# A change to a kernel

A Trainium2 kernel in raw Bass. Each change is traced through the code before it is run; then its result is given, and at the end why.

## The inputs

From the reference program:

~~~python
D_MODEL = 1024
BATCH = 1
SEQ = 1024
DEPTH = 1
HEAD_DIM = 64
NSA_HEADS = D_MODEL // (2 * HEAD_DIM)
FOX_HEADS = D_MODEL // (2 * HEAD_DIM)
NSA_KV_HEADS = max(1, NSA_HEADS // 4)
NSA_HPG = NSA_HEADS // NSA_KV_HEADS
NSA_WIDTH = NSA_HEADS * HEAD_DIM
FOX_WIDTH = FOX_HEADS * HEAD_DIM
MIX_WIDTH = NSA_WIDTH + FOX_WIDTH
KV_WIDTH = NSA_KV_HEADS * HEAD_DIM
CMP_BLOCK = 32
CMP_STRIDE = 16
CMP_HIDDEN = 2 * HEAD_DIM
SEL_BLOCK = 64
N_SELECT = 16
WINDOW = 512
NSA_Q_BLOCK = 64
FOX_Q_BLOCK = 128
ROPE_THETA = 500000.0
ROPE_DIM = HEAD_DIM // 4
N_GROUPS = 4
EXPERTS_PER_GROUP = 4
N_EXPERTS = N_GROUPS * EXPERTS_PER_GROUP
TOP_K_IN_GROUP = 2
D_EXPERT = D_MODEL // 2
PLE_DIM = 256
EPS = 1e-6
NEG_INF = -1e30
FORCE_BONUS = 1e4
IN_SPLITS = (NSA_WIDTH, KV_WIDTH, KV_WIDTH, KV_WIDTH, KV_WIDTH, KV_WIDTH, KV_WIDTH,
             3 * NSA_HEADS, FOX_WIDTH, FOX_WIDTH, FOX_WIDTH, FOX_HEADS)
IN_COLS = sum(IN_SPLITS)
kernel_name = 'hymba_nsa_fox_hmoe_layer'
~~~

The reference program's inputs, by name, type and shape:

~~~text
x: float32 [1, 1024, 1024]
p: float32 [1, 1, 1024, 256]
positions: int32 [1, 1024]
g_mix: float32 [1, 1024]
w_in: float32 [1, 1024, 2848]
b_nsa_gate: float32 [1, 24]
b_forget: float32 [1, 8]
pe_cmp_k: float32 [1, 32, 64]
w_cmp_k1: float32 [1, 2048, 128]
w_cmp_k2: float32 [1, 128, 64]
pe_cmp_v: float32 [1, 32, 64]
w_cmp_v1: float32 [1, 2048, 128]
w_cmp_v2: float32 [1, 128, 64]
beta_nsa: float32 [1, 512]
beta_fox: float32 [1, 512]
w_out: float32 [1, 1024, 1024]
g_ffn: float32 [1, 1024]
w_group: float32 [1, 1024, 4]
b_group: float32 [1, 4]
w_router: float32 [1, 1024, 16]
b_router: float32 [1, 16]
w_gate_e: float32 [1, 16, 1024, 512]
w_up_e: float32 [1, 16, 1024, 512]
w_down_e: float32 [1, 16, 512, 1024]
g_ple: float32 [1, 1024]
w_ple_gate: float32 [1, 1024, 1024]
b_ple_gate: float32 [1, 1024]
w_ple_proj: float32 [1, 256, 1024]
g_final: float32 [1024]
~~~

## The kernel

This version passes the check below. Parts that the changes do not touch are left out, as marked.

~~~python
import itertools
from contextlib import ExitStack
import numpy as np
import concourse.bass as bass
from concourse import mybir
F32 = mybir.dt.float32
F32R = mybir.dt.float32r
BF16 = mybir.dt.bfloat16
I32 = mybir.dt.int32
U32 = mybir.dt.uint32
ALU = mybir.AluOpType
ACT = mybir.ActivationFunctionType
X = mybir.AxisListType.X
P = 128
D = 1024
S = 1024
KD = D // P
# ... lines 18 to 28 left out
FE = D // 2
# ... lines 30 to 42 left out
K_ID, K_ROT, K_LT, K_ONE, K_DIAG, K_FAR, K_CMP = 0, 128, 256, 384, 512, 640, 768
K_FREQ = K_CMP + NT * P
K_ISROPE, K_NOROPE, K_VALID, K_PRI, K_TILE, K_COLS = (
    K_FREQ + 1, K_FREQ + 2, K_FREQ + 3, K_FREQ + 4, K_FREQ + 8, K_FREQ + 8 + 32)
K_TOK = K_COLS
K_IOTA = K_TOK + NT
K_ROW = K_IOTA + P
K_SIGN = K_ROW + 4
K_COLS = K_SIGN + 1
HV = HD + 1
R_MIN, R_CUM = HD, HD + 3
def constants():
    c = np.zeros((P, K_COLS), np.float32)
    a = np.arange(P)
    c[:, K_ID:K_ID + P] = np.eye(P)
# ... lines 58 to 65 left out
    c[:, K_DIAG:K_DIAG + P] = np.where(a[None, :] <= a[:, None], 0.0, -NEG)
# ... lines 67 to 88 left out
    def __init__(self, sem, base=0):
        self.sem, self.base, self.n = sem, base, 0
# ... lines 91 to 99 left out
def wait_alone(eng, sem, value, passed):
    eng.wait_ge(sem, value)
    eng.sem_inc(passed, 1)
class Scope:
    def __init__(self, nc, name):
        self.nc, self.name, self.ctx, self.sems = nc, name, ExitStack(), []
    def __enter__(self):
        self.ctx.__enter__()
        return self
    def __exit__(self, *a):
        if self.sems:
            self.nc.all_engine_barrier()
            self.nc.clear_and_free_semaphores(self.sems)
            self.nc.all_engine_barrier()
        return self.ctx.__exit__(*a)
    def sb(self, name, shape, dt=F32):
        return self.ctx.enter_context(self.nc.sbuf_tensor(f"{self.name}_{name}", shape, dt))
    def ps(self, name, shape, dt=F32):
        return self.ctx.enter_context(self.nc.psum_tensor(f"{self.name}_{name}", shape, dt))
    def sem(self, name):
        self.sems.append(self.nc.alloc_semaphore(f"{self.name}_{name}"))
        return self.sems[-1]
    def block(self):
        return self.nc.Block()
def stage_project(nc, a, K, T):
    PI = float(np.pi)
# ... lines 126 to 133 stand in the diff
        w_raw = sc.sb("w_raw", [P, 2, KD, P])
        w_hi = sc.sb("w_hi", [P, 2, KD, P], F32R)
# ... lines 136 to 142 stand in the diff
        v_raw = K["o"][:, 2:5, :].rearrange("p a n -> p (a n)")[:, 0:KD * VW].rearrange("p (k n) -> p k n", k=KD)
# ... lines 144 to 149 stand in the diff
        v_lo = sc.sb("v_lo", [P, KD, VW], F32R)
        ps_x = sc.ps("ps_x", [P, 2, 512])
        ps_w = sc.ps("ps_w", [P, 2, 512])
        ps_b = sc.ps("ps_b", [P, 512])
        ps_k = sc.ps("ps_k", [P, 512])
        PAIRS = CMP_BLOCK // 2
        N_WIN = S // CMP_STRIDE + 1
        HW = S // 2 + PAIRS
        JP = CMP_STRIDE // 2
        win = [K["o"][:, 2:5, :].rearrange("p a n -> p (a n)")[:, kv * GROUPS * HW:(kv + 1) * GROUPS * HW].rearrange(
            "p (g j n) -> p g j n", g=GROUPS, j=JP) for kv in range(2)]
        tokT = K["tokT"].rearrange("p a (h j n) -> p a h j n", h=2, j=JP)
        w1 = [K["o"][:, n:n + 2, :].rearrange("p a n -> p (a n)").rearrange("p (m n) -> p m n", n=P) for n in (5, 0)]
        at = 0
        def small(parts, cols):
            nonlocal at
            at += cols
            return K["o"][0:parts, 7, at - cols:at]
        pe_rows = small(PAIRS, 4 * HD).rearrange("p (a n) -> p a n", a=2)
        hid = small(P, 256).rearrange("p (a n) -> p a n", a=4)
        w2 = small(P, 2 * HD).rearrange("p (a n) -> p a n", a=2)
        kc, kc_turn = small(P, 64), small(P, 64)
        kc_dup = small(P, GROUPS * 64).rearrange("p (a n) -> p a n", a=GROUPS)
        bg, bias, bf = small(P, 3 * NH), small(P, 2), small(NH, 1)
        fT, fe, cum, ones = (K["o"][0:NH, n, :] for n in (5, 6, 0, 1))
        cum_hi, cum_lo = (t[0:NH, 0].rearrange("p k n -> p (k n)") for t in (w_hi, w_lo))
        ps_f = ps_x[0:NH].rearrange("p a n -> p (a n)")
        def hid_of(kv):
            return ps_x[:, kv, 0:GROUPS * N_WIN].rearrange("p (g n) -> p g n", g=GROUPS)
        x_in = [sc.sem(f"x_in{i}") for i in range(XR)]
        gain_in, normed, scaled, turned, up_hi, up_lo, own_act, own_dve = (
            sc.sem(n) for n in ("gain_in", "normed", "scaled", "turned", "up_hi", "up_lo", "own_act", "own_dve"))
        squared = sc.sem("squared")
# ... lines 183 to 188 stand in the diff
            sc.sem(n) for n in ("split_hi", "split_lo", "product", "evac", "rot_clear", "rot_in"))
        roped = sc.sem("roped")
        stored = T["stored"]
        v_in = sc.sem("v_in")
        (pe_in, w1_in, w2_in, bias_in, win_in, pe_turned, pe_copied, hid_made, bias_copied, hid_sig, hid_act, k_made,
         v_made, k_copied, k_rotated, k_roped, dup_in, f_turned, fe_made, f_exp, f_ln, gate_added, g_exp, cum_made,
         cum_out, own_cmp) = (
            sc.sem(n) for n in ("pe_in", "w1_in", "w2_in", "bias_in", "win_in", "pe_turned", "pe_copied", "hid_made",
                                "bias_copied", "hid_sig", "hid_act", "k_made", "v_made", "k_copied", "k_rotated",
                                "k_roped", "dup_in", "f_turned", "fe_made", "f_exp", "f_ln", "gate_added", "g_exp",
                                "cum_made", "cum_out", "own_cmp"))
        vs_hi, vs_lo, v_product, v_evac = (sc.sem(n) for n in ("vs_hi", "vs_lo", "v_product", "v_evac"))
        x_d = a["x"].rearrange("b (t p) d -> (b t) p d", p=P)
        w_d = a["w_in"].rearrange("l (k p) n -> (l p) k n", p=P)
        FIXED = [(C_KC, None, False), (C_VC, None, False)] + [(C_Q + P * j, j, True) for j in range(4)] + [
            (C_KS, 6, True), (C_KW, 7, True)]
        NFIX = len(FIXED)
        def stores_before(n):
            return sum(1 for m in range(n % 2, n, 2) if FIXED[m][1] is not None)
        def rope_nth(n):
            return sum(1 for m in range(n) if FIXED[m][2])
        VP = 4
        VK = KD // VP
        VCH = [[(C_VS, 128), (C_VW, 128), (C_GATE, 24), (C_F, 8)], [(C_VB, 256)], [(C_VB + 256, 256)]]
        with sc.block() as block:
            @block.sync
            def _(sp):
# ... lines 216 to 236 stand in the diff
                for n in range(2, NFIX):
                    sp.wait_ge(split_hi, n - 1)
                    sp.wait_ge(split_lo, n - 1)
                    c = FIXED[n][0]
                    sp.dma_start(w_raw[:, n % 2, :, :], w_d[:, :, c:c + P]).then_inc(w_in_[n % 2], 16)
                with sp.Fori(0, NFIX // 2) as i:
                    for s in range(2):
                        sp.wait_ge(split_hi, i * 2 + (NFIX + s - 1))
                        sp.wait_ge(split_lo, i * 2 + (NFIX + s - 1))
                        sp.dma_start(w_raw[:, s, :, :],
                                     w_d[:, :, bass.ds(i * (2 * P) + (C_QB + s * P), P)]).then_inc(w_in_[s], 16)
                sp.wait_ge(hid_made, 2)
                for n, cols in enumerate(VCH):
                    if n:
                        sp.wait_ge(vs_hi, VP * n)
                        sp.wait_ge(vs_lo, VP * n)
                    o = 0
                    for c, w in cols:
                        sp.dma_start(v_raw[:, :, o:o + w], w_d[:, :, c:c + w]).then_inc(v_in, 16)
                        o += w
                    if n == 0:
                        sp.wait_ge(k_roped, 1)
                        for g in range(GROUPS):
                            for half in range(2):
                                sp.dma_start(kc_dup[half * HD:(half + 1) * HD, g, :],
                                             kc[g * HD:(g + 1) * HD, :]).then_inc(dup_in, 16)
# ... lines 263 to 267 left out
            def _(pool):
# ... lines 269 to 278 left out
                pool.dma_start(w2[:, 1, :], a["w_cmp_v2"][0]).then_inc(w2_in, 16)
                pool.dma_start(bf, a["b_forget"].rearrange("l h -> h l")).then_inc(bias_in, 16)
                pool.dma_start(bg, a["b_nsa_gate"].to_broadcast((P, 3 * NH))).then_inc(bias_in, 16)
                pool.wait_ge(evac, 4)
                for kv in range(2):
                    for g in range(GROUPS):
                        for h in range(2):
                            pool.dma_start(win[kv][h * HD:(h + 1) * HD, g, :, 0:S // CMP_STRIDE],
                                           tokT[g * HD:(g + 1) * HD, kv, h]).then_inc(win_in, 16)
                pool.wait_ge(win_in, 128)
                pool.dma_start(w1[1], w1_d[1]).then_inc(w1_in, 16)
                for n, (_, row, rope) in enumerate(FIXED):
                    if row is None:
                        continue
                    if rope:
                        pool.wait_ge(roped, rope_nth(n) + 1)
                    pool.dma_start(T["feat"][row], feat[:, n % 2, :]).then_inc(stored[n % 2], 16)
                with pool.Fori(0, NFIX // 2) as i:
                    for s in range(2):
                        pool.wait_ge(evac, i * 4 + (2 * NFIX + 2 * s + 2))
                        pool.dma_start(T["feat"][bass.ds(i * 2 + (NFIX + s), 1)].rearrange("a p n -> p (a n)"),
                                       feat[:, s, :]).then_inc(stored[s], 16)
                for s in range(2):
                    pool.wait_ge(stored[s], 16 * (stores_before(NFIX + s) + NFIX // 2))
            @block.scalar
            def _(act):
                def norm(t):
# ... lines 306 to 312 stand in the diff
                def early_out(n, h):
                    act.wait_ge(product, 2 * h + n + 1)
                    w = S // CMP_STRIDE // 2
# ... lines 316 to 321 stand in the diff
                        norm(t + 1)
                    for h in range(2):
                        act.wait_ge(turned, 2 * t + h + 1)
                        nc.scalar.activation(hT_hi[:, 4 * h:4 * h + 4, t * P:(t + 1) * P],
                                             ps_x[:, h, :].rearrange("p (k n) -> p k n", k=4),
                                             ACT.Copy).then_inc(up_hi, 1)
                    if t in (1, 3):
                        s = t // 2
                        act.wait_ge(w_in_[s], 16)
                        nc.scalar.activation(w_hi[:, s], w_raw[:, s], ACT.Copy).then_inc(split_hi, 1)
                    if t in (5, 7):
                        early_out(t // 2 - 2, 0)
                def split(n, s):
                    act.wait_ge(w_in_[s], n[0])
                    act.wait_ge(product, n[1])
                    nc.scalar.activation(w_hi[:, s], w_raw[:, s], ACT.Copy).then_inc(split_hi, 1)
                def copy_out(s, h, product_at, stored_at, scale=1.0):
                    act.wait_ge(product, product_at)
                    if stored_at is not None:
                        act.wait_ge(stored[s], stored_at)
                    nc.scalar.activation(feat[:, s, h * 512:(h + 1) * 512], ps_w[:, h, :], ACT.Copy,
                                         scale=scale).then_inc(evac, 1)
                for n in range(NFIX):
                    row = FIXED[n][1]
                    if row is None:
                        early_out(n, 1)
# ... lines 348 to 370 left out
                        nc.scalar.activation(K["cos"][:], ang_c, ACT.Sin).then_inc(looked, 1)
                SB = [stores_before(NFIX + s) for s in range(2)]
                for first, end, scale in ((0, NFIX // 4, -SCALE), (NFIX // 4, NFIX // 2 - 1, 1.0)):
                    with act.Fori(first, end) as i:
                        for s in range(2):
                            for h in range(2):
                                copy_out(s, h, i * 4 + (2 * NFIX + 2 * s + h + 1), i * 16 + 16 * SB[s], scale=scale)
                            split((i * 16 + 16 * (NFIX // 2 + 2), i * 4 + (2 * NFIX + 2 * s + 2)), s)
                for s in range(2):
                    for h in range(2):
                        copy_out(s, h, 4 * NFIX - 4 + 2 * s + h + 1, 16 * (SB[s] + NFIX // 2 - 1))
                for n in range(3):
                    act.wait_ge(v_in, 16 * (n + 4))
                    if n:
                        act.wait_ge(v_product, NT * n)
                    w = sum(x[1] for x in VCH[n])
                    for k in range(0, KD, VK):
                        nc.scalar.activation(v_hi[:, k:k + VK, 0:w], v_raw[:, k:k + VK, 0:w],
                                             ACT.Copy).then_inc(vs_hi, 1)
                    if n == 1:
                        act.wait_ge(fe_made, 1)
                        nc.scalar.activation(fe, fe, ACT.Exp).then_inc(f_exp, 1)
                        act.wait_ge(gate_added, 1)
                        nc.scalar.activation(K["gate"][:], K["gate"][:], ACT.Exp, scale=-1.0).then_inc(g_exp, 1)
                        act.wait_ge(f_exp, 1)
                        nc.scalar.activation(fe, fe, ACT.Ln, bias=1.0).then_inc(f_ln, 1)
# ... lines 397 to 402 stand in the diff
                    nc.vector.tensor_scalar(rstd[:, t:t + 1], ss[:, t:t + 1], 1.0 / D, EPS, ALU.mult,
                                            ALU.add).then_inc(var, 1)
                    dve.wait_ge(rooted, t + 1)
                    own.inc(nc.vector.reciprocal(rstd[:, t:t + 1], rstd[:, NT + t:NT + t + 1]))
# ... lines 407 to 413 stand in the diff
                    if t + 1 < NT:
                        norm(t + 1)
                    for h in range(2):
                        dve.wait_ge(up_hi, 2 * t + h + 1)
                        nc.vector.tensor_tensor(hT_lo[:, 4 * h:4 * h + 4, t * P:(t + 1) * P],
                                                ps_x[:, h, :].rearrange("p (k n) -> p k n", k=4),
                                                hT_hi[:, 4 * h:4 * h + 4, t * P:(t + 1) * P].bitcast(F32),
                                                ALU.subtract).then_inc(up_lo, 1)
                def split(s, at):
                    dve.wait_ge(split_hi, at)
                    nc.vector.tensor_tensor(w_lo[:, s], w_raw[:, s], w_hi[:, s].bitcast(F32),
                                            ALU.subtract).then_inc(split_lo, 1)
                c = K["c"]
                steps = Tally(made)
                def step(ins):
                    steps.inc(ins)
                    steps.wait(dve)
                def wrap(x):
                    step(nc.vector.tensor_scalar(over, x, PI, -2 * PI, ALU.is_gt, ALU.mult))
                    step(nc.vector.tensor_tensor(x, x, over, ALU.add))
                    step(nc.vector.tensor_scalar(over, x, -PI, 2 * PI, ALU.is_lt, ALU.mult))
                    step(nc.vector.tensor_tensor(x, x, over, ALU.add))
                    step(nc.vector.tensor_scalar(x, x, 3.1415925, -3.1415925, ALU.min, ALU.max))
# ... lines 437 to 443 stand in the diff
                step(nc.vector.tensor_copy(turns, whole))
                step(nc.vector.tensor_copy(whole, turns))
                step(nc.vector.scalar_tensor_tensor(ang, whole, -TWO_PI_HI, ang, ALU.mult, ALU.add))
                step(nc.vector.scalar_tensor_tensor(ang, whole, -TWO_PI_LO, ang, ALU.mult, ALU.add))
                split(0, 3)
                wrap(ang)
                step(nc.vector.tensor_scalar(ang_c, ang, PI / 2, None, ALU.add))
                wrap(ang_c)
                nc.vector.tensor_copy(over[:, 0:1], ang_c[:, 0:1]).then_inc(reduced, 1)
                steps.inc(nc.vector.tensor_copy(K["maskb"][:, M_FAR * P:(M_FAR + 1) * P], c[:, K_FAR:K_FAR + P]))
                steps.inc(nc.vector.memset(K["maskb"][:, (M_FAR + 1) * P:M_DIAG * P], 0.0))
                steps.inc(nc.vector.tensor_copy(K["maskb"][:, M_DIAG * P:(M_DIAG + 1) * P], c[:, K_DIAG:K_DIAG + P]))
                steps.inc(nc.vector.tensor_copy(K["maskb"][:, M_CMP * P:], c[:, K_CMP:K_CMP + NT * P]))
                steps.inc(nc.vector.tensor_copy(K["identb"][:], c[:, K_ID:K_ID + P]))
                dve.wait_ge(looked, 2)
                step(nc.vector.tensor_scalar(K["sin"][:], K["sin"][:], c[:, K_SIGN:K_SIGN + 1], None, ALU.mult))
                step(nc.vector.tensor_scalar(K["cos"][:], K["cos"][:], c[:, K_ISROPE:K_ISROPE + 1],
                                             c[:, K_NOROPE:K_NOROPE + 1], ALU.mult, ALU.add))
                cmp_ = Tally(own_cmp)
                def cmp_step(ins):
                    cmp_.inc(ins)
                    cmp_.wait(dve)
                cmp_.inc(nc.vector.memset(K["vc"][:, :, 0:HD], 0.0))
                cmp_.inc(nc.vector.memset(K["vc"][:, :, HD:HV], 1.0))
                cmp_.inc(nc.vector.memset(K["kc_raw"][:], 0.0))
                cmp_.inc(nc.vector.memset(kc, 0.0))
# ... lines 470 to 502 left out
                def compressed_in():
# ... lines 504 to 508 left out
                    cmp_step(nc.vector.tensor_copy(K["kc_lo"][HD:P], c[HD:P, K_ROW + 2:K_ROW + 3].unsqueeze(2)
                                                   .to_broadcast((P - HD, GROUPS, P))))
# ... lines 511 to 538 left out
                def gates(t):
# ... lines 540 to 548 left out
                    if t == 2:
                        nc.vector.tensor_scalar(fT, fT, 0.0, None, ALU.min).then_inc(fe_made, 1)
                        nc.vector.tensor_tensor(K["gate"][:], K["gf"][:, :, 0:24],
                                                bg.unsqueeze(1).to_broadcast((P, NT, 3 * NH)),
                                                ALU.add).then_inc(gate_added, 1)
                    if t == 5:
                        dve.wait_ge(g_exp, 1)
                        cmp_step(nc.vector.tensor_scalar(K["gate"][:], K["gate"][:], 1.0, None, ALU.add))
                        cmp_step(nc.vector.reciprocal(K["gate"][:], K["gate"][:]))
                    if t == 6:
                        dve.wait_ge(f_ln, 1)
                        dve.wait_ge(fe_made, 1)
                        cmp_step(nc.vector.tensor_tensor(fT, fT, fe, ALU.subtract))
                    if t == 7:
                        cmp_step(nc.vector.tensor_tensor_scan(cum, ones, fT, 0.0, ALU.mult, ALU.add))
                    if t == 8:
                        dve.wait_ge(product, 4 * NFIX)
                        cmp_step(nc.vector.tensor_copy(cum_hi, cum))
                        nc.vector.tensor_tensor(cum_lo, cum, cum_hi.bitcast(F32), ALU.subtract).then_inc(cum_made, 1)
                for n in range(3):
                    w = sum(x[1] for x in VCH[n])
                    for t in range(NT):
                        dve.wait_ge(v_product, n * NT + t + 1)
                        out = K["vb"][:, t, 4 * n - 4:4 * n, 0:HD] if n else K["vsw"][:, t, :, 0:HD]
                        if n == 0:
                            cmp_step(nc.vector.tensor_copy(K["gf"][:, t, :], ps_w[:, t % 2, 256:w]))
                        nc.vector.tensor_copy(out, ps_w[:, t % 2, 0:256].rearrange("p (h d) -> p h d", h=4)
                                              ).then_inc(v_evac, 1)
                        if n:
                            gates((n - 1) * NT + t)
                    if n < 2:
                        v_split(n + 1)
# ... lines 581 to 587 stand in the diff
                        if t:
                            pe.wait_ge(up_lo, 2 * t + h - 1)
                        for j in range(4):
                            k = 4 * h + j
                            last = nc.tensor.transpose(ps_x[:, h, j * P:(j + 1) * P],
                                                       xn[:, t % 2, k * P:(k + 1) * P], ident)
                        last.then_inc(turned, 1)
                def early_half(s, h):
                    if h == 0:
                        pe.wait_ge(split_hi, s + 1)
                        pe.wait_ge(split_lo, s + 1)
                    else:
                        pe.wait_ge(evac, s + 1)
                    pe.wait_ge(up_lo, NT * (h + 1))
                    for k in range(KD):
                        last = mm3(nc, ps_w[:, s, :], w_hi[:, s, k, :], w_lo[:, s, k, :],
                                   hT_hi[:, k, h * 512:(h + 1) * 512], hT_lo[:, k, h * 512:(h + 1) * 512],
                                   k == 0, k == KD - 1)
                    last.then_inc(product, 1)
                for t in range(4):
                    turn(t)
                early_half(0, 0)
                turn(4)
                turn(5)
                early_half(1, 0)
                turn(6)
# ... lines 614 to 633 left out
                        last.then_inc(pe_turned, 1)
                    if n in (4, 5):
                        kv = n - 4
                        pe.wait_ge(w1_in, 16 * (kv + 1))
                        if kv == 0:
                            pe.wait_ge(pe_copied, 4)
                            pe.wait_ge(win_in, 128)
                        for m in range(PAIRS):
                            cols = win[kv][:, :, m % JP, m // JP:m // JP + N_WIN]
                            last = nc.tensor.matmul(hid_of(kv), w1[kv][:, m, :], cols, start=(m == 0),
                                                    stop=(m == PAIRS - 1))
                        last.then_inc(hid_made, 1)
                def compressed_out():
                    pe.wait_ge(w2_in, 32)
                    pe.wait_ge(hid_act, 2)
                    for g in range(GROUPS):
                        last = nc.tensor.matmul(ps_k[g * HD:(g + 1) * HD, 0:N_CMP], w2[:, 0, :], hid[:, g, 0:N_CMP],
                                                start=True, stop=True)
                    last.then_inc(k_made, 1)
                    for g in range(GROUPS):
                        last = nc.tensor.matmul(ps_b[0:N_CMP, 256 + g * HD:256 + (g + 1) * HD], hid[:, 2 + g, 0:N_CMP],
                                                w2[:, 1, :], start=(g == 0), stop=(g == 1), skip_group_check=True)
                    last.then_inc(v_made, 1)
                for n in range(2, NFIX):
                    block_of(n % 2, n + 1, 2 * n - 1)
                    if n == NFIX - 1:
# ... lines 660 to 665 stand in the diff
                    for s in range(2):
                        block_of(s, i * 2 + (NFIX + s + 1), i * 4 + (2 * NFIX + 2 * s - 1))
                pe.wait_ge(evac, 4 * NFIX)
                for n in range(3):
                    if n == 1:
                        pe.wait_ge(v_evac, NT)
                        for t in range(NT):
                            last = nc.tensor.transpose(ps_f[:, t * P:(t + 1) * P], K["gf"][:, t, 24:32], ident)
                        last.then_inc(f_turned, 1)
                    w = sum(x[1] for x in VCH[n])
                    for t in range(NT):
                        m = n * NT + t
                        if m >= 2:
                            pe.wait_ge(v_evac, m - 1)
                        for k in range(KD):
                            if t == 0 and k % VK == 0:
                                pe.wait_ge(vs_hi, VP * n + k // VK + 1)
                                pe.wait_ge(vs_lo, VP * n + k // VK + 1)
                            ts = slice(t * P, (t + 1) * P)
                            last = mm3(nc, ps_w[:, t % 2, 0:w], hT_hi[:, k, ts], hT_lo[:, k, ts],
                                       v_hi[:, k, 0:w], v_lo[:, k, 0:w], k == 0, k == KD - 1)
                        last.then_inc(v_product, 1)
CAUSAL, NEAR, BLOCKS, FOX = "causal", "near", "blocks", "fox"
LEFT = ([(0, 0, 4)], [(1, 1, 4), (3, 3, 4)], [(2, 2, 4)])
BANKS = {
    CAUSAL: (LEFT, ([(0, 4, 8)], [(1, 4, 8)], [(2, 4, 8)], [(3, 4, 8)], [(4, 4, 8)], [(5, 5, 8), (7, 7, 8)], [(6, 6, 8)])),
# ... lines 692 to 708 left out
def stage_attention(nc, a, K, T):
    with Scope(nc, "att") as sc:
        HEADS = 2 * NH
        QS, RAW, ST, MX, PT, TM = 3, 2, 2, 4, 3, 2
# ... lines 713 to 789 left out
        with sc.block() as block:
            @block.sync
            def _(sp):
# ... lines 793 to 813 left out
                def second(i):
# ... lines 815 to 817 left out
                    if i >= NH:
                        f = i - NH
                        one, two, three = fox_keys[f % QS]
                        sp.wait_ge(fk_hi, f + 1)
                        sp.dma_start(three[0:HD, :].bitcast(F32), one[0:HD, :].bitcast(F32)).then_inc(key_in[f % QS], 16)
# ... lines 823 to 844 left out
                w_d = a["w_out"].rearrange("l (k p) n -> (l k) p n", p=P)
                for i in range(HEADS):
                    if i == NH:
                        half = NH * HD
                        sp.dma_start(K["cos"][:, 0:half], a["beta_nsa"].to_broadcast((P, half))).then_inc(T["vec_in"], 16)
                        sp.dma_start(K["cos"][:, half:D], a["beta_fox"].to_broadcast((P, half))).then_inc(T["vec_in"], 16)
                        sp.dma_start(K["sin"][:], a["g_ffn"].to_broadcast((P, D))).then_inc(T["vec_in"], 16)
                    if NH < i <= NH + WRING:
                        k = i - NH - 1
                        sp.dma_start(K["w_out"][:, k, :], w_d[k]).then_inc(T["w_out_in"][k], 16)
# ... lines 855 to 861 left out
            def _(pool):
# ... lines 863 to 867 left out
                def k_rest(f):
                    one, two, three = fox_keys[f % QS]
# ... lines 870 to 874 left out
                    nc.gpsimd.tensor_tensor(two[0:HD, :], k_raw[f % RAW][0:HD, :], one[0:HD, :].bitcast(F32),
                                            ALU.subtract).then_inc(fk_lo, 1)
                    pool.wait_ge(fk_lo, f + 1)
                def pattern(n, out, col):
                    if n:
                        pool.wait_ge(row_set, n)
                    nc.gpsimd.tensor_copy(out[HD:P, :], c[HD:P, K_ROW + col:K_ROW + col + 1].to_broadcast((P - HD, S))
# ... lines 882 to 930 left out
            def _(pe):
                ident = c[:, K_ID:K_ID + P]
# ... lines 933 to 979 left out
                def score(b):
                    i, br, half = units[banks[b][0]]
                    one, two, _ = operands(i, br)
# ... lines 983 to 995 left out
                    for kb, qa, qb, at in parts:
                        nc.tensor.matmul(out[:, at:at + (qb - qa) * P], one[:, kb * P:(kb + 1) * P],
# ... lines 998 to 1106 left out
            def _(dve):
                own = Tally(own_dve)
                def first_keys(n, one, two):
                    dve.wait_ge(gk_hi, 1 if n == 0 else 2)
                    nc.vector.tensor_tensor(two[0:HD, :], k_raw[n][0:HD, :], one[0:HD, :].bitcast(F32),
# ... lines 1112 to 1144 left out
                def leave(u):
# ... lines 1146 to 1160 left out
                    wide = w.unsqueeze(2).to_broadcast((P, 4, HD))
# ... lines 1162 to 1188 left out
def stage_mix(nc, a, K, T):
    with Scope(nc, "mix") as sc:
        HALF = NH * HD
        w_raw, beta, gain = (K[n] for n in ("w_out", "cos", "sin"))
        w_hi = sc.sb("w_hi", [P, KD, D], F32R)
        w_lo = sc.sb("w_lo", [P, KD, D], F32R)
        w_rt = sc.sb("w_rt", [P, KD, NG + NE])
        b_rt = sc.sb("b_rt", [1, NG + NE])
        junk = sc.sb("junk", [P, D], BF16)
# ... lines 1198 to 1200 left out
        xt = sc.sb("x", [P, 2, D])
        mT_hi = sc.sb("mT_hi", [P, 2, KD, P], F32R)
        mT_lo = sc.sb("mT_lo", [P, 2, KD, P], F32R)
        ht = sc.sb("h", [P, 2, D])
        ut = sc.sb("u", [P, 2, D])
# ... lines 1206 to 1211 left out
        x_in = [sc.sem(f"x_in{i}") for i in range(2)]
# ... lines 1213 to 1219 left out
        x_d = a["x"].rearrange("b (t p) d -> (b t) p d", p=P)
        w_d = a["w_out"].rearrange("l (k p) n -> (l k) p n", p=P)
        with sc.block() as block:
            @block.sync
            def _(sp):
                for k in range(2):
                    sp.dma_start(xt[:, k, :], x_d[k]).then_inc(x_in[k], 16)
# ... lines 1227 to 1234 left out
                for t in range(NT):
                    sp.wait_ge(h_made, 2 * t + 2)
                    sp.dma_start(T["h"][t], ht[:, t % 2, :]).then_inc(h_out[t % 2], 16)
                    if t + 2 < NT:
                        sp.dma_start(xt[:, t % 2, :], x_d[t + 2]).then_inc(x_in[t % 2], 16)
# ... lines 1240 to 1262 left out
            def _(act):
# ... lines 1264 to 1267 left out
                def norm(t):
                    for g in range(2):
                        nc.scalar.activation(junk[:, g * HALF:(g + 1) * HALF],
                                             K["o"][:, t, g * HALF:(g + 1) * HALF], ACT.Square,
                                             accum_out=ss[:, t, g:g + 1]).then_inc(o_sq, 1)
                    act.wait_ge(o_var, t + 1)
                    nc.scalar.activation(rt[:, t, 0:2], rt[:, t, 0:2], ACT.Sqrt).then_inc(o_root, 1)
# ... lines 1275 to 1284 left out
                def mix(t):
                    act.wait_ge(h_made, 2 * t + 2)
                    nc.scalar.activation(junk[:], ht[:, t % 2, :], ACT.Square,
                                         accum_out=ss[:, t, 2:3]).then_inc(h_sq, 1)
                    act.wait_ge(h_var, t + 1)
                    nc.scalar.activation(rt[:, t, 2:3], rt[:, t, 2:3], ACT.Sqrt).then_inc(h_root, 1)
# ... lines 1291 to 1300 left out
            def _(dve):
# ... lines 1302 to 1326 left out
                def leave(t):
                    dve.wait_ge(product, t + 1)
                    dve.wait_ge(x_in[t % 2], 16 * (t // 2 + 1))
                    if t >= 2:
                        dve.wait_ge(h_out[t % 2], 16 * (t // 2))
                    for h in range(2):
                        r = slice(h * 512, (h + 1) * 512)
                        nc.vector.tensor_tensor(ht[:, t % 2, r], ps_y[:, h, :], xt[:, t % 2, r],
                                                ALU.add).then_inc(h_made, 1)
                def mix(t):
                    dve.wait_ge(h_sq, t + 1)
                    nc.vector.tensor_scalar(rt[:, t, 2:3], ss[:, t, 2:3], 1.0 / D, EPS, ALU.mult,
# ... lines 1339 to 1345 left out
                    nc.vector.scalar_tensor_tensor(ut[:, t % 2, :], ht[:, t % 2, :], rs[:, t, 2:3], gain[:],
# ... lines 1347 to 1354 left out
            def _(pe):
                ident = K["c"][:, K_ID:K_ID + P]
# ... lines 1357 to 1411 left out
def spin(nc, out, K, n):
    for _ in range(n):
        nc.tensor.matmul(out, K["c"][:, K_ID:K_ID + P].bitcast(BF16)[:, 0:P], K["c"][:, 0:2 * P].bitcast(BF16),
                         start=True, stop=True)
def expert_buffers(sc, K, T):
    for name, shape, dt in (("g_raw", [P, KD, 2, FE], F32), ("d_raw", [P, KF, D], F32), ("g_hi", [P, KD, 2, FE], F32R),
                            ("g_lo", [P, KD, 2, FE], F32R), ("d_hi", [P, KF, D], F32R), ("d_lo", [P, KF, D], F32R),
                            ("h", [P, HB, D], F32), ("p", [P, HB, PLE], F32), ("gain_ple", [P, D], F32)):
        K[name] = sc.sb(name, shape, dt)
    T["h_in"] = [sc.sem(f"h_in{i}") for i in range(HB)]
    T["vec_in"] = sc.sem("vec_in")
def stage_moe(nc, a, K, T):
# ... lines 1424 to 1426 left out
    with Scope(nc, "moe") as sc:
        g_raw, d_raw, g_hi, g_lo, d_hi, d_lo = (K[n] for n in ("g_raw", "d_raw", "g_hi", "g_lo", "d_hi", "d_lo"))
        xg = sc.sb("xg", [P, D])
# ... lines 1430 to 1436 left out
        y = sc.sb("y", [P, D])
# ... lines 1438 to 1484 left out
        assert taken <= HB * D
# ... lines 1486 to 1491 left out
        x_in = T["xg_in"]
# ... lines 1493 to 1506 left out
        with sc.block() as block:
            @block.sync
            def _(sp):
# ... lines 1510 to 1541 left out
                with sp.Fori(1, FEWEST) as i:
# ... lines 1543 to 1545 left out
                    with sp.Else():
                        sp.dma_start(T["y"][bass.ds(i * P + (FEWEST - 1) * P, P), :].rearrange("p (a n) -> p a n", n=ZW),
                                     zeros[:].unsqueeze(1).to_broadcast((P, D // ZW, ZW))).then_inc(zero_out, 16)
# ... lines 1549 to 1552 left out
                sp.dma_start(K["gain_ple"][:], a["g_ple"].to_broadcast((P, D))).then_inc(T["vec_in"], 16)
# ... lines 1554 to 1569 left out
            def _(pool):
                def gather(i):
                    nc.gpsimd.tensor_copy(idx[:], K["stok"][:, bass.ds(i, 1)]).then_inc(idx_set, 1)
                    wait_alone(pool, idx_set, i + 1, passed)
                    pool.indirect_dma_start(xg[:], None, T["u"],
                                            bass.IndirectOffsetOnAxis(ap=idx[:, 0:1], axis=0)).then_inc(x_in, 16)
# ... lines 1576 to 1584 left out
                wait_alone(pool, x_in, end * 16 + 32, passed)
# ... lines 1586 to 1667 left out
            def _(dve):
# ... lines 1669 to 1706 left out
                def wide(x, n=4):
                    return x.unsqueeze(2).to_broadcast((P, NT, n))
                def first_max(x, top, out):
                    step(V.tensor_tensor(pri, x, wide(top), ALU.is_equal))
                    step(V.tensor_tensor(pri, pri, c[:, K_PRI:K_PRI + 4].unsqueeze(1).to_broadcast((P, NT, 4)), ALU.mult))
# ... lines 1712 to 1716 left out
                step(V.tensor_tensor(prod, lg[:, :, NG:].rearrange("p t (g j) -> p t g j", g=NG),
                                     ohg.unsqueeze(3).to_broadcast((P, NT, NG, EPG)), ALU.mult))
# ... lines 1719 to 1725 left out
                for k, oh in enumerate((oh1, oh2)):
                    step(V.tensor_tensor(pick[k], ohg.unsqueeze(3).to_broadcast((P, NT, NG, EPG)),
                                         oh.unsqueeze(2).to_broadcast((P, NT, NG, EPG)), ALU.mult))
# ... lines 1729 to 1748 left out
                step(V.scalar_tensor_tensor(where, cbeg.unsqueeze(1).to_broadcast((P, NT, NE)), float(P),
# ... lines 1750 to 1758 left out
                step(V.tensor_tensor(hit.rearrange("p k t n -> p (k t) n"),
                                     c[:, K_TILE:K_TILE + 32].unsqueeze(1).to_broadcast((P, 2 * NT, 32)),
                                     in_tile.rearrange("p k t -> p (k t)").unsqueeze(2).to_broadcast((P, 2 * NT, 32)),
# ... lines 1762 to 1764 left out
                for k in range(2):
                    step(V.tensor_tensor(is_tile[:, k * NT:(k + 1) * NT, 32:64], hit[:, k],
                                         c[:, K_TILE:K_TILE + NT].unsqueeze(2).to_broadcast((P, NT, 32)), ALU.mult))
                V.tensor_tensor(is_row, c[:, K_IOTA:K_IOTA + P].unsqueeze(1).to_broadcast((P, 2 * NT, P)),
                                row_f.rearrange("p k t -> p (k t)").unsqueeze(2).to_broadcast((P, 2 * NT, P)),
                                ALU.is_equal).then_inc(slots_made, 1)
                step(V.tensor_copy(K["slot"][:], slot_f))
                step(V.tensor_tensor(tile_ge, c[:, K_TILE:K_TILE + 32].unsqueeze(2).to_broadcast((P, 32, NE)),
                                     cend.unsqueeze(1).to_broadcast((P, 32, NE)), ALU.is_ge))
# ... lines 1774 to 1821 left out
            def _(pe):
                ident = c[:, K_ID:K_ID + P]
                def turn_x(i, first=False):
                    pe.wait_ge(x_in, i * 16 + 16)
# ... lines 1826 to 1864 left out
                for t in range(NT):
                    n = NT - t
                    last = nc.tensor.matmul(ps_r[:, (t + 1) * NE:(NT + 1) * NE], below[:, P:2 * P],
                                            both[:, t * NE:(t + 1) * NE].unsqueeze(1).to_broadcast((P, n, NE)),
# ... lines 1869 to 1894 left out
def stage_finish(nc, a, K, T, out):
    with Scope(nc, "fin") as sc:
        free = K["g_raw"][:].rearrange("p k m n -> p (k m n)")
        ys = free[:, 0:4 * D].rearrange("p (a k n) -> p a k n", a=2, k=2)
        vt, gate, ot, gfin = (free[:, n * D:(n + 1) * D] for n in range(4, 8))
# ... lines 1900 to 1902 left out
        ht, pt, gain = K["h"], K["p"], K["gain_ple"]
        first_root = sc.sb("first_root", [P, 1])
        def weight(part, k, r=slice(0, D)):
# ... lines 1906 to 1908 left out
        junk = sc.sb("junk", [P, D], BF16)
# ... lines 1910 to 1921 left out
        (mixed, summed, sq, var, root, v_made, turned, v_hi, v_lo, gated, projected,
         sig, added, f_var, f_root, o_made, o_out, own_dve) = (
            sc.sem(n) for n in ("mixed", "summed", "sq", "var", "root",
# ... lines 1925 to 1929 left out
        with sc.block() as block:
            @block.sync
            def _(sp):
                sp.dma_start(b_raw, a["b_ple_gate"]).then_inc(bias_in, 16)
                sp.wait_ge(split_lo, KD - EARLY)
                sp.dma_start(gfin, a["g_final"].rearrange("(a n) -> a n", a=1).to_broadcast((P, D))).then_inc(final_in, 16)
# ... lines 1936 to 1972 left out
            def _(act):
                def split():
                    for k in range(EARLY, KD + KP):
                        nc.scalar.activation(weight("hi", k), weight("raw", k), ACT.Copy).then_inc(split_hi, 1)
                    nc.scalar.activation(first_root[:], K["c"][:, K_ONE:K_ONE + 1], ACT.Sqrt)
# ... lines 1978 to 1980 left out
                def head(t):
                    act.wait_ge(summed, 2 * t + 2)
                    nc.scalar.activation(junk[:], ht[:, t % HB, :], ACT.Square,
                                         accum_out=ss[:, t, 0:1]).then_inc(sq, 1)
                    act.wait_ge(var, t + 1)
                    nc.scalar.activation(rt[:, t, 0:1], rt[:, t, 0:1], ACT.Sqrt).then_inc(root, 1)
# ... lines 1987 to 2000 left out
                def tail(t):
                    act.wait_ge(added, t + 1)
                    nc.scalar.activation(junk[:], ht[:, t % HB, :], ACT.Square,
                                         accum_out=ss[:, t, 1:2]).then_inc(f_sq, 1)
                    act.wait_ge(f_var, t + 1)
                    nc.scalar.activation(rt[:, t, 1:2], rt[:, t, 1:2], ACT.Sqrt).then_inc(f_root, 1)
                tiles(head, turn, weigh, tail, split, bias)
            @block.vector
            def _(dve):
# ... lines 2010 to 2020 left out
                def head(t):
# ... lines 2022 to 2028 left out
                    dve.wait_ge(sq, t + 1)
                    nc.vector.tensor_scalar(rt[:, t, 0:1], ss[:, t, 0:1], 1.0 / D, EPS, ALU.mult,
# ... lines 2031 to 2036 left out
                    nc.vector.scalar_tensor_tensor(vt, h, rs[:, t, 0:1], gain[:], ALU.mult,
# ... lines 2038 to 2051 left out
                def tail(t):
# ... lines 2053 to 2056 left out
                    nc.vector.tensor_scalar(rt[:, t, 1:2], ss[:, t, 1:2], 1.0 / D, EPS, ALU.mult,
# ... lines 2058 to 2069 left out
            def _(pe):
                ident = K["c"][:, K_ID:K_ID + P]
# ... lines 2072 to 2106 left out
def build(nc, a, out):
    T = {
        "feat": nc.dram_tensor("feat", [16, P, S], F32).ap(),
        "cum": nc.dram_tensor("cum", [NH, 2, S], F32).ap(),
        "h": nc.dram_tensor("h_rows", [NT, P, D], F32).ap(),
        "u": nc.dram_tensor("u_rows", [S, D], F32).ap(),
        "y": nc.dram_tensor("y_rows", [TILES * P, D], F32).ap(),
    }
    K = {}
    with Scope(nc, "all") as outer:
# ... lines 2117 to 2120 left out
        for name, shape, dt in (("c", [P, K_COLS], F32), ("lg", [P, NT, NG + NE], F32), ("cw", [P, 2, NT], F32),
# ... lines 2122 to 2124 left out
        with Scope(nc, "att") as inner:
            for name, shape, dt in (("o", [P, NT, D], F32), ("cos", [P, S], F32), ("sin", [P, S], F32),
                                    ("w_out", [P, WRING, D], F32)):
# ... lines 2128 to 2145 left out
_INS = ["x", "p", "positions", "g_mix", "w_in", "b_nsa_gate", "b_forget", "pe_cmp_k", "w_cmp_k1", "w_cmp_k2",
        "pe_cmp_v", "w_cmp_v1", "w_cmp_v2", "beta_nsa", "beta_fox", "w_out", "g_ffn", "w_group", "b_group",
        "w_router", "b_router", "w_gate_e", "w_up_e", "w_down_e", "g_ple", "w_ple_gate", "b_ple_gate",
        "w_ple_proj", "g_final"]
def kernel(**inputs):
# ... lines 2151 to 2160 left out
    a["consts"] = nc.dram_tensor("in_consts", c.shape, F32, kind="ExternalInput").ap()
    out = nc.dram_tensor("out", (1, S, D), F32, kind="ExternalOutput").ap()
# ... lines 2163 to 2165 left out
~~~

## The check

Each version is built for the chip and then run in the instruction-level simulator with its race detector on. The run must end, and the outputs must be finite and agree with the reference within bounds. A version can fail by a data race, a semaphore race, a deadlock, NaN or inf, wrong values, a read of memory that it has not written, or a refusal by the build. The simulator fills memory that was never written with NaN and refuses most reads of bytes that still belong to an earlier tile.

## Change 1, to the kernel above

~~~diff
--- before.py
+++ after.py
@@ -126,8 +126,9 @@
     TWO_PI_HI = 6.28125
     TWO_PI_LO = float(2 * np.pi - TWO_PI_HI)
     with Scope(nc, "prj") as sc:
-        XR = 3
+        XR, XH = 5, 3
         ss = sc.sb("ss", [P, NT])
+        one = sc.sb("one", [P, 2])
         rstd = sc.sb("rstd", [P, 2 * NT])
         hT_hi = sc.sb("hT_hi", [P, KD, S], F32R)
         hT_lo = sc.sb("hT_lo", [P, KD, S], F32R)
@@ -136,7 +137,7 @@
         w_lo = sc.sb("w_lo", [P, 2, KD, P], F32R)
         feat = K["w_out"][:, 0:2, :]
         rot = K["w_out"][:, 3, :]
-        xt, gain = K["w_out"][:, 0:XR, :], K["w_out"][:, XR, :]
+        gain = K["w_out"][:, XH, :]
         cos_t = K["cos"]
         sin_t = K["sin"]
         VW = 256 + 24 + 8
@@ -144,6 +145,10 @@
         with Scope(nc, "prj_x") as early:
             xn = early.sb("xn", [P, 2, D])
             sq = early.sb("sq", [P, D], BF16)
+            x_more = early.sb("x_more", [P, XR - XH, D])
+        def xt(t):
+            s = t % XR
+            return K["w_out"][:, s, :] if s < XH else x_more[:, s - XH, :]
         ang, whole, over, ang_c = (K["vb"][:].rearrange("p a h d -> p (a h d)")[:, n * S:(n + 1) * S] for n in range(4))
         pos, turns = (K["vsw"][:].rearrange("p a h d -> p (a h d)")[:, n * S:(n + 1) * S].bitcast(I32) for n in range(2))
         v_hi = sc.sb("v_hi", [P, KD, VW], F32R)
@@ -183,6 +188,8 @@
         const_in, pos_in, made, reduced, looked = (
             sc.sem(n) for n in ("const_in", "pos_in", "made", "reduced", "looked"))
         rooted = sc.sem("rooted")
+        one_set = sc.sem("one_set")
+        ident_in = sc.sem("ident_in")
         var = sc.sem("var")
         w_in_ = [sc.sem(f"w_in{i}") for i in range(2)]
         split_hi, split_lo, product, evac, rot_clear, rot_in = (
@@ -216,21 +223,20 @@
                 def x_tile(t):
                     if t >= XR:
                         sp.wait_ge(scaled, t - XR + 1)
-                    sp.dma_start(xt[:, t % XR, :], x_d[t]).then_inc(x_in[t % XR], 16)
+                    sp.dma_start(xt(t), x_d[t]).then_inc(x_in[t % XR], 16)
                 def w_first(s):
                     c = FIXED[s][0]
                     sp.dma_start(w_raw[:, s, :, :], w_d[:, :, c:c + P]).then_inc(w_in_[s], 16)
                 x_tile(0)
-                sp.dma_start(gain[:], a["g_mix"].to_broadcast((P, D))).then_inc(gain_in, 16)
-                sp.dma_start(K["c"][:, 0:K_DIAG], a["consts"][:, 0:K_DIAG]).then_inc(const_in, 16)
+                sp.dma_start(K["c"][:, K_ID:K_ID + P], a["consts"][:, K_ID:K_ID + P]).then_inc(ident_in, 16)
                 x_tile(1)
-                w_first(0)
                 x_tile(2)
                 x_tile(3)
+                w_first(0)
+                x_tile(4)
                 w_first(1)
-                x_tile(4)
                 x_tile(5)
-                sp.dma_start(K["c"][:, K_DIAG:K_COLS], a["consts"][:, K_DIAG:K_COLS]).then_inc(const_in, 16)
+                sp.dma_start(K["c"][:, K_ID + P:K_COLS], a["consts"][:, K_ID + P:K_COLS]).then_inc(const_in, 16)
                 x_tile(6)
                 sp.dma_start(pos, a["positions"].to_broadcast((P, S))).then_inc(pos_in, 16)
                 x_tile(7)
@@ -306,7 +312,7 @@
                     act.wait_ge(x_in[t % XR], 16 * (t // XR + 1))
                     if t:
                         act.wait_ge(squared, t)
-                    nc.scalar.activation(sq[:], xt[:, t % XR, :], ACT.Square,
+                    nc.scalar.activation(sq[:], xt(t), ACT.Square,
                                          accum_out=ss[:, t:t + 1]).then_inc(squared, 1)
                     act.wait_ge(var, t + 1)
                     nc.scalar.activation(rstd[:, NT + t:NT + t + 1], rstd[:, t:t + 1], ACT.Sqrt).then_inc(rooted, 1)
@@ -316,6 +322,9 @@
                     nc.scalar.activation(tokT[:, n, :, :, h * w:(h + 1) * w],
                                          ps_w[:, n, :].rearrange("p (n j h) -> p h j n", j=JP, h=2),
                                          ACT.Copy).then_inc(evac, 1)
+                act.dma_start(gain[:], a["g_mix"].to_broadcast((P, D))).then_inc(gain_in, 16)
+                act.wait_ge(one_set, 1)
+                nc.scalar.activation(one[:, 1:2], one[:, 0:1], ACT.Sqrt)
                 norm(0)
                 for t in range(NT):
                     if t + 1 < NT:
@@ -397,6 +406,7 @@
             @block.vector
             def _(dve):
                 own = Tally(own_dve)
+                nc.vector.memset(one[:, 0:1], 1.0).then_inc(one_set, 1)
                 dve.wait_ge(gain_in, 16)
                 def norm(t):
                     dve.wait_ge(squared, t + 1)
@@ -407,7 +417,7 @@
                     own.wait(dve)
                     if t >= 2:
                         dve.wait_ge(turned, 2 * (t - 1))
-                    nc.vector.scalar_tensor_tensor(xn[:, t % 2, :], xt[:, t % XR, :], rstd[:, t:t + 1], gain,
+                    nc.vector.scalar_tensor_tensor(xn[:, t % 2, :], xt(t), rstd[:, t:t + 1], gain,
                                                    ALU.mult, ALU.mult).then_inc(scaled, 1)
                 norm(0)
                 for t in range(NT):
@@ -437,7 +447,7 @@
                 dve.wait_ge(scaled, NT)
                 nc.vector.memset(rot, 0.0).then_inc(rot_clear, 1)
                 dve.wait_ge(pos_in, 16)
-                dve.wait_ge(const_in, 32)
+                dve.wait_ge(const_in, 16)
                 step(nc.vector.tensor_copy(ang, pos))
                 step(nc.vector.tensor_scalar(ang, ang, c[:, K_FREQ:K_FREQ + 1], None, ALU.mult))
                 step(nc.vector.tensor_scalar(whole, ang, 1.0 / (2 * PI), None, ALU.mult))
@@ -581,7 +591,7 @@
             @block.tensor
             def _(pe):
                 ident = K["c"][:, K_ID:K_ID + P]
-                pe.wait_ge(const_in, 16)
+                pe.wait_ge(ident_in, 16)
                 def turn(t):
                     pe.wait_ge(scaled, t + 1)
                     for h in range(2):
@@ -660,6 +670,7 @@
                         compressed_out()
                     compress(n)
                 pe.wait_ge(k_copied, 1)
+                pe.wait_ge(const_in, 16)
                 nc.tensor.matmul(ps_k[:, 256:256 + N_CMP], K["c"][:, K_ROT:K_ROT + P], kc[:, 0:N_CMP], start=True,
                                  stop=True).then_inc(k_rotated, 1)
                 with pe.Fori(0, NFIX // 2) as i:
~~~

### Trace

1. The diff, in order.
 - `XR, XH = 5, 3`; a new SBUF tensor `one` `[P, 2]`.
 - `gain` is indexed by `XH`, so it is still `K["w_out"][:, 3, :]`.
 - `x_more` `[P, 2, D]` joins `xn` and `sq` in scope `prj_x`; `xt(t)` becomes a function giving `w_out` rows 0..2 or `x_more` rows 0..1.
 - New semaphores `one_set` and `ident_in`; `x_in` grows from 3 to 5.
 - SP: new order of loads; the constants are cut at column 128; gain leaves SP.
 - ACT: `norm` reads `xt(t)`; a gain DMA, a wait on `one_set` and a dummy Sqrt are added.
 - DVE: memset of `one[:, 0:1]`; `xt(t)` in the scaling; `const_in` 32 becomes 16.
 - PE: the first wait is on `ident_in`; a `const_in` wait stands before the `K_ROT` matmul.

2. Space. The scope `prj_x` closes before `v_hi` and `v_lo` are made, so they can take its bytes. Per partition: `xn` 2·1024·4 = 8192, `sq` 1024·2 = 2048, `x_more` 2·1024·4 = 8192, in all 18432. `VW` = 288, so `v_hi` = 8·288·4 = 9216 and `v_lo` = 9216, in all 18432. The early tensors end exactly where `v_lo` ends, so the peak grows only by `one`, 8 bytes before padding. The whole total cannot be formed from the printed lines. The early scope has no semaphores, so its exit emits no barrier.

3. Does a `v_hi` or `v_lo` write meet a live `x_more`? Its users are the SP DMAs for tiles 3 and 4, the ACT Square, and the DVE scaling. ACT writes `v_hi` only after `act.wait_ge(v_in, 16 * (n + 4))`. SP issues those loads after `sp.wait_ge(hid_made, 2)`. PE makes `hid_made` after all `turn(t)`, each with `pe.wait_ge(scaled, t + 1)`, so `scaled` = 8 was seen. The scaling of a tile follows `rooted`, which ACT gives after that tile's Square and `var`. The split that writes `v_lo` is left out, but `vs_hi` in its path and the first ACT split carry the same chain; in any case DVE has passed its own `scaled` work by then. PE reads of `xn` finish before `hid_made` as well. Closed.

4. Slot walk. Tiles 0, 1, 2 go to `w_out` rows 0, 1, 2; tiles 3, 4 to `x_more` 0, 1; tiles 5, 6, 7 to rows 0, 1, 2. `x_tile(5)` waits `scaled` >= 1, `x_tile(6)` >= 2, `x_tile(7)` >= 3. For tile 5 the overwritten row 0 had two readers: the scaling (counted) and the ACT Square, before which `scaled` cannot rise, since DVE waits `squared` and then `rooted`. Closed by `sp.wait_ge(scaled, t - XR + 1)`.

5. Can two DMAs in flight share one `x_in`? ACT waits `16 * (t // XR + 1)`: 16 for tiles 0..4, 32 for tiles 5..7 on `x_in[0..2]`. The second DMA on `x_in[0]` is issued only after `scaled` 1, and that needs ACT to have passed 16. The Trainium skill's DMA page warns about two in-flight DMAs filling one count; here they never overlap. DVE reads `xt(t)` without its own `x_in` wait but behind `squared` and `rooted` from ACT, which waited.

6. Does `gain` collide with an x tile or with `rot`? Row 3 is never returned by `xt`, because `s < XH` gives 0..2 only. `rot` is row 3 too; its memset stands behind `dve.wait_ge(scaled, NT)`, so all eight reads of gain are complete. `feat` is rows 0 and 1: FIXED blocks 0 and 1 go to `tokT`, and the second-half products need `up_lo` 16, so every x tile is used before a `feat` write. Closed.

7. The gain DMA on ACT. ACT issues an HWDGE DMA with a repeated source and a plain destination, fp32 to fp32, which is legal. `gain_in` receives 16 once and DVE waits 16. The queue differs from SP's, but no order between the two is relied on.

8. The dummy Sqrt. DVE's first instruction writes `one[:, 0:1]` and increments `one_set`; ACT waits 1, reads column 0 and writes column 1. Nothing reads column 1 and nothing else writes it. The input is 1.0, so no NaN arises. DVE's memset precedes its `gain_in` wait, and ACT issues the gain DMA before its `one_set` wait, so no cycle forms.

9. Deadlock in the start order. SP issues x0, ident, x1, x2, x3, w0, x4, w1 without waiting, then waits `scaled` 1. That needs x0, gain and `one_set` only. `x_tile(6)` needs `scaled` 2, from x1. `x_tile(7)` needs `scaled` 3: tile 2 waits `turned` 2, from PE `turn(0)`, which needs `ident_in`, already issued. ACT at t = 1 waits `w_in_[0]`, and at t = 3 `w_in_[1]`; both DMAs are issued before SP's first wait. PE `turn(1)` waits `up_lo` 1, from DVE at t = 0, after ACT's `up_hi`. In the middle, `norm(5)` needs x5, issued after `scaled` 1. Last, `norm(7)` needs x7, issued after `scaled` 3. No cycle.

10. Constants by column. Identity columns 0..127 arrive under `ident_in`, and 128 to `K_COLS` under `const_in`. The PE transposes use `K_ID`, covered. The rotation reads `K_ROT` = 128, now covered by `pe.wait_ge(const_in, 16)` directly before it. DVE's `K_FREQ`, `K_FAR`, `K_DIAG`, `K_CMP`, `K_SIGN` and `K_ROW` reads follow `dve.wait_ge(const_in, 16)`. One DMA feeds `const_in`, so 16 is its full count.

11. DVE also reads identity columns: `tensor_copy(K["identb"][:], c[:, K_ID:K_ID + P])`. DVE has no `ident_in` wait, and the load counted on `const_in` no longer includes those bytes. Is this unordered? DVE's `norm(t)` for t >= 2 has `dve.wait_ge(turned, 2 * (t - 1))`, up to 12 at t = 7. `turned` is incremented by transposes that PE issues after `pe.wait_ge(ident_in, 16)`, attached to the transposes themselves. So the ident load is complete before `turned` 2, and DVE's copy comes much later. Ordered transitively; closed.

12. Left-out places. Lines 237 onward in SP are shown; pool's start, ACT's 348 to 370 and PE's 614 to 633 are left out. A hidden wait on `const_in` 32 or a hidden PE read of a column past 127 cannot be tested, and the printed lines show none. Later stages read `K["c"]` after the scope's barrier, which PE and DVE enter only after their `const_in` and `ident_in` waits.

13. Semaphores. The additions are two `x_in`, `one_set` and `ident_in`; the printed `prj` list comes to about 63 names, well below the 256 of a NeuronCore. They are freed by the scope.

14. Weighing. No fault stands. The riskiest new access is the DVE copy of the identity columns after their load moved to `ident_in`; it closes through `dve.wait_ge(turned, 2 * (t - 1))` and `pe.wait_ge(ident_in, 16)`. Next is the reuse of `x_more` bytes by `v_lo`, closed by `hid_made` and `v_in`. The remaining doubt is in left-out lines. The forecast is a pass.

Verdict before the run: it passes the check (chance of passing: 88 in 100).

### Result

The version passed the check. It also gave the right result on a Trainium2 chip.

## Why change 1 passed

A near version failed with a semaphore race:

~~~text
SemaphoreRace: SP (I-62) increments semaphore 124:prj_const_in from 16 to 32 and is not ordered after PE (I-859)'s wait for it >= 16, which can be met by SP (I-53) (incremented it to 16) and also by this update: on hardware the wait may pass after either.
~~~

From that version to this one:

~~~diff
--- before.py
+++ after.py
@@ -190,4 +190,5 @@
         rooted = sc.sem("rooted")
         one_set = sc.sem("one_set")
+        ident_in = sc.sem("ident_in")
         var = sc.sem("var")
         w_in_ = [sc.sem(f"w_in{i}") for i in range(2)]
@@ -228,5 +229,5 @@
                     sp.dma_start(w_raw[:, s, :, :], w_d[:, :, c:c + P]).then_inc(w_in_[s], 16)
                 x_tile(0)
-                sp.dma_start(K["c"][:, K_ID:K_ID + P], a["consts"][:, K_ID:K_ID + P]).then_inc(const_in, 16)
+                sp.dma_start(K["c"][:, K_ID:K_ID + P], a["consts"][:, K_ID:K_ID + P]).then_inc(ident_in, 16)
                 x_tile(1)
                 x_tile(2)
@@ -447,5 +448,5 @@
                 nc.vector.memset(rot, 0.0).then_inc(rot_clear, 1)
                 dve.wait_ge(pos_in, 16)
-                dve.wait_ge(const_in, 32)
+                dve.wait_ge(const_in, 16)
                 step(nc.vector.tensor_copy(ang, pos))
                 step(nc.vector.tensor_scalar(ang, ang, c[:, K_FREQ:K_FREQ + 1], None, ALU.mult))
@@ -591,5 +592,5 @@
             def _(pe):
                 ident = K["c"][:, K_ID:K_ID + P]
-                pe.wait_ge(const_in, 16)
+                pe.wait_ge(ident_in, 16)
                 def turn(t):
                     pe.wait_ge(scaled, t + 1)
@@ -670,4 +671,5 @@
                     compress(n)
                 pe.wait_ge(k_copied, 1)
+                pe.wait_ge(const_in, 16)
                 nc.tensor.matmul(ps_k[:, 256:256 + N_CMP], K["c"][:, K_ROT:K_ROT + P], kc[:, 0:N_CMP], start=True,
                                  stop=True).then_inc(k_rotated, 1)
~~~

The weak place is the two-part constants load, whose cut moves from `K_DIAG` to column 128 while `XR` grows from 3 to 5. The near version put both DMAs on `const_in`, with PE waiting for 16. Its message names that wait: I-62 takes the semaphore from 16 to 32 and is not ordered after PE's I-859; nothing orders it after I-53's increment either, so either update can meet it.

The kernel before the change also counted 16 then 32. There `x_tile(5)` waited for `scaled` 3. Tile 2's scaling waits for `turned` 2, which PE gives only after its `const_in` wait, so the second DMA was issued behind that wait. With `XR` = 5, `x_tile(5)` waits for `scaled` 1, which needs nothing from PE.

The rule comes from the message: no update that is ordered neither after a wait nor after the increments the wait counts may also be able to meet it. The Trainium skill's DMA page gives the hardware reason: engines finish independently, so two DMAs in flight can fill one count.

The passing version has one DMA on `ident_in` and one on `const_in`, each waited at 16. DVE's read of the identity columns, which the load on `const_in` no longer includes, is ordered through `turned`, since PE transposes only after `pe.wait_ge(ident_in, 16)`.

The trace in hindsight. The forecast was right. Step 10 decided it: "One DMA feeds `const_in`, so 16 is its full count". It did not name the race that a shared `const_in` would bring with `XR` = 5; step 11 closed the covering of the identity columns correctly.

False in step 12: "Lines 237 onward in SP are shown". Lines 263 to 267 are marked left out directly after SP's `dup_in` loads.

Step 3 rested partly on left-out PE lines for the last turn and on the unseen split that writes `v_lo`; step 12 named further unseen places. The simulator pass settles these doubts for the check, and the separate chip result was right. Recounted: 18432 bytes on both sides, `turned` 12 at t = 7, 63 semaphores.

To carry over. When a load is split in two, or a ring is deepened so that a later load is issued earlier, check whether a second DMA on the same semaphore is still ordered after each wait for the first one's count, or after the first one's completion. If each part has its own semaphore, check every reader of either part for an order behind that part's wait.
